# A change to a kernel

A Trainium2 kernel in raw Bass. Each change is traced through the code before it is run; then its result is given, and at the end why.

## The inputs

From the reference program:

~~~python
D_MODEL = 1024
BATCH = 1
SEQ = 512
DEPTH = 1
HY_WIDTH = 512
HY_GROUPS = 8
HY_ORDER = 2
HY_EMB = 33
HY_BANDS = (HY_EMB - 1) // 2
HY_FILT_HIDDEN = 64
HY_FAST_DECAY = 0.3
HY_SLOW_DECAY = 1.5
HY_DECAY_TARGET = 1e-2
HY_MAX_DECAY = math.log(HY_DECAY_TARGET) / HY_FAST_DECAY
HY_MIN_DECAY = math.log(HY_DECAY_TARGET) / HY_SLOW_DECAY
HY_COLS = 3 * HY_WIDTH
RW_WIDTH = 512
RW_HEAD = 64
RW_HEADS = RW_WIDTH // RW_HEAD
RW_LORA_W = 64
RW_LORA_A = 64
RW_LORA_G = 128
RW_GN_EPS = 64e-5
RW_SIZES = [RW_WIDTH, RW_WIDTH, RW_WIDTH, RW_LORA_W, RW_LORA_W, RW_LORA_A, RW_LORA_A, RW_LORA_G]
RW_OFFSETS = [sum(RW_SIZES[:i + 1]) for i in range(len(RW_SIZES) - 1)]
RW_COLS = sum(RW_SIZES)
GATE_COLS = 2 * D_MODEL
IN_COLS = HY_COLS + RW_COLS + GATE_COLS
FFN_HIDDEN = ((8 * D_MODEL + 3 * 256 - 1) // (3 * 256)) * 256
DN_ALPHA = (2.0 * DEPTH) ** 0.25
DN_BETA = (8.0 * DEPTH) ** -0.25
LN_EPS = 1e-5
DEPTH_2 = 2
N_MIXERS = 2
MLA_HEADS = 8
MLA_Q_LORA = 256
MLA_V = 128
def setup_inputs(seed=0):
    out = dict(first_inputs(seed))
    for name, value in second_inputs(seed + 1).items():
        if name != "x":
            out[name + "_2"] = value
    return out
def setup_inputs(seed=0):
    import zlib
    import numpy as np
    out = dict(_drawn_inputs(seed))
    spreads = {}
    factors = {'hy_conv_b': 8.0,
     'hy_filt_b1': 5.184,
     'hy_filt_b2': 4.902,
     'hy_filt_b3': 3.768,
     'hy_sin_freq': 8.0,
     'rw_w2': 6.246,
     'rw_a0': 8.0,
     'rw_a2': 2.994,
     'rw_k_k': 8.0,
     'rw_k_a': 6.172,
     'rw_gn_w': 8.0,
     'rw_gn_b': 8.0,
     'ln1_b': 2.724,
     'ln2_b': 2.877,
     'mla_q_norm_2': 8.0,
     'mla_kv_norm_2': 8.0,
     'hgrn_lb_logits_2': 8.0,
     'hgrn_out_norm_2': 5.924}
    for name, (base, spread) in spreads.items():
        noise = np.random.default_rng([zlib.crc32(name.encode()), seed]).standard_normal(out[name].shape)
        drawn = base * np.exp(spread * noise) if base else spread * noise
        out[name] = __import__('jax').numpy.asarray(drawn.astype(out[name].dtype))
    for name, factor in factors.items():
        out[name] = (out[name] * factor).astype(out[name].dtype)
    return out
~~~

## The kernel

This version passes the check below. Parts that the changes do not touch are left out, as marked.

~~~python
import math
from contextlib import ExitStack
import numpy as np
import concourse.bass as bass
from concourse import mybir
ALU = mybir.AluOpType
ACT = mybir.ActivationFunctionType
F32 = mybir.dt.float32
F32R = mybir.dt.float32r
I32 = mybir.dt.int32
U32 = mybir.dt.uint32
P = 128
SEQ, D = 512, 1024
TT, DT = SEQ // P, D // P
HYW, RWW = 512, 512
HALF = SEQ // 2
HT = 4
FFN = 2816
FT = FFN // P
RC = 64
# ... lines 21 to 23 left out
LEVELS = 7
# ... lines 25 to 30 stand in the diff
TWO_PI = 2.0 * math.pi
# ... lines 32 to 72 left out
    row, to = i[:, None] % RC, i[None, :RC]
# ... lines 74 to 77 left out
    lev = []
# ... lines 79 to 99 left out
        right = np.tile((np.arange(P // 2) // m)[None, :], (1, TT))
# ... lines 101 to 103 left out
def build(nc, t, c, out):
    with ExitStack() as ctx:
        def sb(name, shape, dt=F32):
            return ctx.enter_context(nc.sbuf_tensor(name, shape, dt))
        def sem(name):
            return ctx.enter_context(nc.semaphore(name))
# ... lines 110 to 117 left out
        def wait(eng, s, value):
            if not (isinstance(value, int) and value <= 0):
                eng.wait_ge(s, value)
# ... lines 121 to 135 left out
        STAGE = SMALL + 7 * P
# ... lines 137 to 147 left out
        xhi, xlo = (place(f"x_by_channel_{n}", STAGE + k * DT * SEQ, [P, DT, SEQ], F32R) for k, n in enumerate(("hi", "lo")))
        yhT, yrT = (place(f"{n}_out_by_channel", STAGE + LATE + k * HT * SEQ, [P, HT, SEQ])[:, :, :]
                    for k, n in enumerate(("hyena", "rwkv")))
        PS = ctx.enter_context(nc.psum_tensor("psum_banks", [P, 8, 512], F32))
# ... lines 152 to 165 left out
        half_mu = par[:, N1:N1 + PAR1["rw_mu"][1]]
        assert N1 + PAR1["rw_mu"][1] <= P
        def col(name, j=0, n=1):
            at = PAR1[name][0] if name in PAR1 else P + PAR2[name][0]
            return par[:, at + j:at + j + n]
# ... lines 171 to 173 left out
        chunks_done = sem("chunks_done")
# ... lines 175 to 182 left out
        parts = []
# ... lines 184 to 188 left out
        def load_chunk(sp, base, i, j, src, view=None):
            n = base + SLOTS * i + j
            wait(sp, lo_done, n - SLOTS + 1)
            slot = (base + j) % SLOTS
            dst = ring[:, slot, :] if view is None else view(ring[:, slot, :])
            sp.dma_start(dst, src).then_inc(weights_in[slot], 16)
        def split_high(act, base, i, j):
            at = base + j
            n = at + SLOTS * i
            if isinstance(n, int) and n >= chunk[0]:
                return
            act.wait_ge(weights_in[at % SLOTS], 16 * (i + at // SLOTS + 1))
            wait(act, chunks_done, n - SPLITS + 1)
            nc.scalar.activation(whi[:, at % SPLITS, :], ring[:, at % SLOTS, :], ACT.Copy).then_inc(hi_done, 1)
# ... lines 203 to 205 left out
        def split_low(pool, first, end):
            def one(n, j):
                pool.wait_ge(hi_done, n + 1)
                nc.gpsimd.tensor_tensor(wlo[:, j % SPLITS, :], ring[:, j % SLOTS, :], whi[:, j % SPLITS, :].bitcast(F32),
                                        ALU.subtract).then_inc(lo_done, 1)
            rounds = (end - first) // SLOTS
            for i in rolled(pool, rounds):
                for j in range(SLOTS):
                    one(SLOTS * i + first + j, first + j)
            for n in range(first + SLOTS * rounds, end):
                one(n, n)
        def chunk_split(pe, base, i, j):
            pe.wait_ge(lo_done, base + SLOTS * i + j + 1)
            return whi[:, (base + j) % SPLITS, :], wlo[:, (base + j) % SPLITS, :]
        def kview(w, kt=DT):
# ... lines 221 to 226 left out
        def columns(bank, w, act_, kt=DT):
            wh, wl = (kview(p_, kt) for p_ in w)
            for k in range(kt):
                last = products(bank, (wh[:, k, :], wl[:, k, :]), (act_[0][:, k, :], act_[1][:, k, :]), k == 0, k == kt - 1)
            return last
# ... lines 232 to 252 left out
        def stage_setup():
            par_step = sem("param_step")
            ROWS_CLEAR, TURNED, READY = 1, 2, 3
# ... lines 256 to 269 left out
            def sp(e):
                load_x(e, 0)
                load_x(e, 1)
                load_chunk(e, 0, 0, 0, w[:, :, bass.ts(0, P)], kview)
                load_x(e, 2)
                load_x(e, 3)
                load_chunk(e, 0, 0, 1, w[:, :, bass.ts(1, P)], kview)
                e.wait_ge(par_step, ROWS_CLEAR)
                for row in rows[EARLY_ROWS:]:
                    load_row(e, *row)
                for dst, name in ((ones, "ones"), (half_ones, "half_ones")):
                    e.dma_start(dst[:, :], c[name]).then_inc(params_in, 16)
            def act(e):
                e.dma_start(ident[:, :], c["ident"]).then_inc(consts_in, 16)
                e.wait_ge(par_step, ROWS_CLEAR)
                for row in rows[:EARLY_ROWS]:
                    load_row(e, *row)
                turn_x_high(e, 0)
                turn_x_high(e, 1)
                split_high(e, 0, 0, 0)
                turn_x_high(e, 2)
                turn_x_high(e, 3)
                split_high(e, 0, 0, 1)
# ... lines 293 to 315 left out
        def stage_hyena(params):
            a = Area("hyena", end=LATE)
            vh = a(12, SEQ)
            dft = a(2, 2, 2, HALF)
            H = a(2, 2, 2, 2, HYW)
            filt = a(2, 2, TT, HYW)
            Z = x[:, :, :].rearrange("p t (h c) -> p (t h) c", h=2).rearrange("p (f m r) c -> p f m r c", f=2, m=2)
            fw4, window = (x[:, 2 * k:2 * k + 2, :].rearrange("p t (h c) -> p (t h) c", h=2) for k in range(2))
# ... lines 324 to 329 stand in the diff
            ztm = [ztm0, filt[:, 1, 0]]
            idft = filt[:, 0, 1].rearrange("p (r f) c -> p r f c", r=2)
            Eb, Mb = (z.rearrange("p (f r) c -> p f r c", f=2) for z in (yhT, yrT))
# ... lines 333 to 341 left out
            spec, spec_read, even_kept, h1_kept = (sem(n) for n in (
                "half_spectrum", "half_spectrum_read", "even_half_kept", "second_filter_kept"))
            pool_step, pool_done = sem("hy_pool_step"), sem("hy_pool_done")
            y_spec, y_back = sem("y_spectrum"), sem("y_back")
            base = chunk[0]
# ... lines 347 to 352 stand in the diff
                load(2)
# ... lines 354 to 375 left out
            def act(e):
# ... lines 377 to 392 left out
                for ft in range(2):
                    e.wait_ge(spec_read, ft + 1)
                    keep_even(e, 1, ft)
# ... lines 396 to 410 stand in the diff
                for ch in range(HT):
                    e.wait_ge(z_turned, HT * o + ch + 1)
                    nc.scalar.activation(ztm[o][:, :, ch * P:(ch + 1) * P], PS[:, turned_bank(o, ch), :].rearrange("p (k c) -> p k c", k=TT),
                                         ACT.Copy).then_inc(ztm_ready, 1)
# ... lines 415 to 421 left out
            def half_spectrum(ft, re_rows, im_rows):
# ... lines 423 to 429 stand in the diff
                for r in range(2):
# ... lines 431 to 434 left out
            def pe(e):
                mm = nc.tensor.matmul
                for n in range(12):
# ... lines 438 to 463 left out
                    if 7 <= n < 11:
# ... lines 465 to 471 left out
                        for k in range(TT):
                            h, first = k % 2, 2 * P * (k % 2) + k // 2
# ... lines 474 to 482 stand in the diff
                    half_spectrum(ft, ztm[0], ztm[0])
                e.wait_ge(rows_ready, SUMS_READY[1])
# ... lines 485 to 494 stand in the diff
                for ch in range(HT + 2):
# ... lines 496 to 499 left out
                    if ch >= 2:
                        e.wait_ge(rows_ready, Z_READY[ch - 2])
                        turn_z(e, 1, ch - 2)
# ... lines 503 to 512 stand in the diff
                            last.then_inc(y_back, 1)
# ... lines 514 to 519 left out
            def dve(e):
# ... lines 521 to 523 left out
                for n in range(12):
# ... lines 525 to 546 left out
                    if n in (9, 11):
# ... lines 548 to 550 left out
                        link(v.tensor_tensor(sums[o], fwd, bwd, ALU.add))
# ... lines 552 to 558 stand in the diff
                    v.tensor_tensor(Hp[0][:, ft], Eb[:, ft], odd_half(ft), ALU.add)
                    link(v.tensor_tensor(Hm[0][:, ft], Eb[:, ft], odd_half(ft), ALU.subtract))
                    e.sem_inc(spec_read, 1)
# ... lines 562 to 593 left out
# ... lines 594 to 599 stand in the diff
                    even, odd = H[:, 1, ft, 0], H[:, 1, ft, 1]
# ... lines 601 to 607 stand in the diff
            link(v.tensor_scalar(R, R, ROUND, None, ALU.subtract))
# ... lines 609 to 622 stand in the diff
            kv_split = a.at
            sig, rate, G, E0 = (a(2, SEQ) for _ in range(4))
# ... lines 625 to 632 stand in the diff
            b = Area("rwkv_table", at=0, end=TT * D, first=XTOK)
# ... lines 634 to 641 left out
# ... lines 642 to 650 stand in the diff
# ... lines 651 to 656 left out
# ... lines 657 to 662 stand in the diff
            BOTH += [("f", 15)]
            HA, HB, HC, HD = (PS[:, n, :] for n in range(4, 8))
            by_ck = lambda z: z.rearrange("p h (t c) -> p t h c", t=TT)
# ... lines 666 to 671 stand in the diff
                return (ht * LV + lev) * 2 + d + 1
            def unit(tt, p):
                return TT * p + tt
            def other_half(h, p):
                return hf_(h if p else 1 - h)
# ... lines 677 to 687 left out
            def beside(ht, n, front, post, early):
                todo = steps_of(ht)
                at = lambda m: -(-m * len(todo) // (4 * LV))
                for kind, k, h in todo[at(n):at(n + 1)]:
                    if kind == "y":
                        early(k)
                    else:
# ... lines 695 to 720 stand in the diff
                        s.activation(ur[12], ur[12], ACT.Tanh).then_inc(lora_act, 1)
                        s.activation(ur[14], ur[14], ACT.Sigmoid).then_inc(lora_act, 1)
                    begin(i, front)
                for ht in range(HT):
                    for n, (bank, dst) in enumerate(zip(TURNED, (Bt[:, 0], Kt[:, 0], At[:, 0], Bt[:, 1], Kt[:, 1], At[:, 1], Vt))):
                        e.wait_ge(turned, 7 * ht + n + 1)
# ... lines 727 to 734 stand in the diff
                        i = len(order) - 1
                        split_high(e, base, i // SLOTS, i % SLOTS + SPLITS)
                    for lev in range(LV):
                        for d in range(2):
                            e.wait_ge(a_done, step_of(ht, lev, d))
                            s.activation(by_bank(Am[:, d]), PS[:, 2 * d:2 * d + 2, 0:256], ACT.Copy).then_inc(a_kept, 1)
# ... lines 741 to 753 stand in the diff
                    s.activation(yo.rearrange("p (t h c) -> p t h c", t=TT, h=2), by_ck(PS[:, 0:2, 0:256]),
                                 ACT.Copy).then_inc(ya_kept, 1)
# ... lines 756 to 827 left out
            def front_pe(e, ht, k):
                cs = slice(ht * P, (ht + 1) * P)
                if k in (0, 3):
                    if k == 0:
# ... lines 832 to 838 stand in the diff
                        r = slice(64 * d, 64 * d + 64)
                        wide((HA, HB)[d], (a2 if k else w2)[r, cs], ur[13 if k else 12][r, :]).then_inc(lora, 1)
# ... lines 841 to 848 left out
                elif k == 12:
                    e.wait_ge(bonus_in, ht + 1)
                    e.wait_ge(kk_step, key_norm(ht, "roots"))
                    wide(HA, half_ones[:, :], ur[HT + ht]).then_inc(bonus_done, 1)
# ... lines 853 to 859 stand in the diff
# ... lines 860 to 865 left out
            def pe(e):
                mm, tr = nc.tensor.matmul, nc.tensor.transpose
# ... lines 868 to 875 stand in the diff
                    AR = AR2[:, ht % 2]
                    wait(e, ya_kept, ht)
                    def turn(n, src):
                        bank = TURNED[n]
# ... lines 880 to 888 left out
                    for d in range(2):
# ... lines 890 to 893 left out
                        for tt in range(TT):
                            for h in range(2):
                                last = mm(PS[hf_(1 - h), TURNED[3 * d + 2], hf_(tt)], AR[0:RC, d, tt, 0, hf_(h)], ident[0:RC, 0:RC], start=True, stop=True)
# ... lines 897 to 907 stand in the diff
# ... lines 908 to 944 left out
                    for lev in range(LV):
                        for d in range(2):
                            if lev:
# ... lines 948 to 954 stand in the diff
                                if lev + 1 < LV:
                                    last_t = inverse_step(d, 0, tt, "T", X, Am)
                                inverse_step(d, 0, tt, "X", Am, X)
                            if lev + 1 < LV:
# ... lines 959 to 961 left out
                                e.wait_ge(t_done, (ht * (LV - 1) + lev) * 2 + d + 1)
# ... lines 963 to 1005 stand in the diff
                            for p, h, r in quads:
                                lhs, rhs = ((U0[hf_(h), d, unit(tt, p), :], Mb) if n % 2 == 0 else (Vt[hf_(h), tt, r], Mk))
# ... lines 1008 to 1013 stand in the diff
                        else:
                            e.wait_ge(s_kept, (NRC - 2) * ht + step - 1)
# ... lines 1016 to 1022 left out
# ... lines 1023 to 1033 stand in the diff
                    for ck in range(NRC):
# ... lines 1035 to 1120 left out
            def dve(e):
# ... lines 1122 to 1126 left out
                def late(ht, *steps):
                    if ht + 1 < HT:
                        for k in steps:
                            front(ht + 1, k)
# ... lines 1131 to 1137 stand in the diff
                    if n == 5:
# ... lines 1139 to 1142 left out
                for ht in range(HT):
                    AR, ends = AR2[:, ht % 2], ends2[:, ht % 2]
                    wait(e, preset, 2 * ht)
                    for d in range(2):
# ... lines 1147 to 1150 left out
                        for tt in range(0, TT, 2):
                            n = (ht * 2 + d) * TT + tt
# ... lines 1153 to 1159 stand in the diff
                            at_x = banks.rearrange("p (t b) c -> p t (b c)", t=2)[:, :, 320:704].rearrange("p t (q c) -> p t q c", q=2)
# ... lines 1161 to 1167 stand in the diff
                            if lev + 1 < LV:
                                ts_ = half(by_bank(T[:, d]), lev, d)
# ... lines 1170 to 1185 stand in the diff
                    for step in range(1, NRC - 1):
                        e.wait_ge(s_done, (NRC - 2) * ht + step)
                        e.wait_ge(maps_kept, 4 * ht + 4)
                        for d in range(2):
                            ck = NRC - 1 - step if d else step
                            ins = v.scalar_tensor_tensor(St[:, d, ck, :], PS[:, 2 + d, 0:RC],
                                                         ends[:, d, ck:ck + 1], St[:, d, ck, :], ALU.mult, ALU.add)
                        ins.then_inc(s_kept, 1)
# ... lines 1194 to 1200 stand in the diff
                    e.wait_ge(yb_done, ht + 1)
                    v.tensor_tensor(yo, yo, PS[:, 6, :], ALU.add).then_inc(y_step, 1)
# ... lines 1203 to 1268 left out
            def sp(e):
                for m in range(SLOTS):
                    load(e, m)
                may = {n: (s, v) for n, s, v in tail["x_may_come"]}
                load_x(e, 0, may["channels"])
                load_x(e, 1, may["masked"])
                load_x(e, 2, may["levels"], may["masked"])
                for m in range(SLOTS, SLOTS + 2):
                    load(e, m)
                load_x(e, 3, may["gate"], may["maps"])
                for m in range(SLOTS + 2, 3 * DT):
                    load(e, m)
# ... lines 1281 to 1425 left out
            def sp(e):
                full = kt // SLOTS
                for i in rolled(e, full):
                    for j in range(SLOTS):
                        load_chunk(e, base, i, j, rows[bass.ds(SLOTS * i + j, 1), :, :].rearrange("o p c -> (o p) c"))
                for j in range(kt - SLOTS * full):
                    load_chunk(e, base, full, j, rows[SLOTS * full + j])
# ... lines 1433 to 1436 left out
            def act(e):
                for k in range(body - SPLITS):
                    chunk_done(e, base, k // SLOTS, k % SLOTS)
                for k in range(body, body + SPLITS):
                    n = base + k
                    e.wait_ge(weights_in[n % SLOTS], 16 * (n // SLOTS + 1))
                    nc.scalar.activation(slot_of(k)[0], ring[:, n % SLOTS, :], ACT.Copy).then_inc(hi_done, 1)
                for k in range(body + SPLITS, kt):
                    n = base + k
                    e.wait_ge(weights_in[n % SLOTS], 16 * (n // SLOTS + 1))
                    e.wait_ge(chunks_done, n - TAIL + 1)
                    nc.scalar.activation(slot_of(k)[0], ring[:, n % SLOTS, :], ACT.Copy).then_inc(hi_done, 1)
# ... lines 1449 to 1641 left out
            def sp(e):
                for i, h in pairs(e):
                    load_chunk(e, base, i, 2 * h, g[:, :, bass.ds((2 * i + h) * P, P)], kview)
                    load_chunk(e, base, i, 2 * h + 1, u[:, :, bass.ds((2 * i + h) * P + ucol, P)], kview)
# ... lines 1646 to 1692 left out
        def stage_mla(ahead):
# ... lines 1694 to 1863 left out
            def exponential(e, n):
                N = (units[n][1] + 1) * P
# ... lines 1866 to 1872 left out
            def keep_pt(e, n):
                N = (units[n][1] + 1) * P
# ... lines 1875 to 2091 left out
            def sp(e):
                for k in range(DT + 2):
                    load_chunk(e, base, k // SLOTS, k % SLOTS, gate_rows[k] if k < DT else proj_rows[k - DT])
# ... lines 2095 to 2147 left out
                    last = tile(e, (xhi, xlo), k, ahead["order"][0], DT, tt, w)
# ... lines 2149 to 2222 left out
        def stage_hgrn():
# ... lines 2224 to 2256 left out
            F_, Q_, G_, V_ = range(4)
# ... lines 2258 to 2263 left out
            HALF_SEQ = SEQ // 2
# ... lines 2265 to 2279 left out
            def sp(e):
                for n, (h, j) in enumerate(ORDER):
                    at = h * P + COLS[j]
                    load_chunk(e, base, n // SLOTS, n % SLOTS, w[:, :, at:at + P], kview)
# ... lines 2284 to 2456 left out
            def gram(e, h, lev):
# ... lines 2458 to 2460 left out
                for tt in range(TT):
                    ts_ = slice(tt * P, (tt + 1) * P)
                    if lev:
                        X_ = Xx[:, n % 2, ts_]
# ... lines 2465 to 2678 left out
# ... lines 2679 to 2686 stand in the diff
        ahead = stage_norm(t["ffn_w_down"][0], hT, FT, ALPHA1, t["ln2_w"][0], t["ln2_b"][0], starts=hidden_starts)
        oT = stage_mla(ahead)
        ahead = stage_norm(t["mla_w_o_2"][0], oT, DT, ALPHA2, t["ln_mix_g_2"][0], t["ln_mix_b_2"][0])
        second_ffn(0, ahead)
        oT, seam = stage_hgrn()
        ahead = stage_norm(t["hgrn_w_o_2"][0], oT, DT, ALPHA2, t["ln_mix_g_2"][1], t["ln_mix_b_2"][1], seam=seam)
# ... lines 2693 to 2765 left out
~~~

## The check

Each version is built for the chip and then run in the instruction-level simulator with its race detector on. The run must end, and the outputs must be finite and agree with the reference within bounds. A version can fail by a data race, a semaphore race, a deadlock, NaN or inf, wrong values, a read of memory that it has not written, or a refusal by the build. The simulator fills memory that was never written with NaN and refuses most reads of bytes that still belong to an earlier tile.

## Change 1, to the kernel above

~~~diff
--- before.py
+++ after.py
@@ -25,6 +25,7 @@
 SLOTS = 4
 SPLITS = 2
 TAIL = 4
+HELD = 4
 ALPHA1 = 2.0 ** 0.25
 ALPHA2 = 4.0 ** 0.25
 LN_EPS, RMS_EPS, GN_EPS = 1e-5, 1e-6, 64e-5
@@ -324,6 +325,7 @@
             scratch = H[:, 0].rearrange("p f m r c -> p (f m r) c")
             feats, hid, arg, rnd, fw = (scratch[:, i, :] for i in range(5))
             skip_row = scratch[0:1, 5:7, :]
+            raw = a(HELD, SEQ)
             H1 = H[:, 1].rearrange("p f m r c -> p (f m r) c")
             sums, ztm0 = [H1[:, 0:4, :], filt[:, 0, 0]], H1[:, 4:8, :]
             diffs = [filt[:, 0, 1], filt[:, 1, 1]]
@@ -347,6 +349,8 @@
             chunk[0] += 12
             w = tiles_of(t["w_in"][0])
             half_ = lambda h: slice(64 * h, 64 * h + 64)
+            spec_banks = lambda ft, odd: PS[:, 4 * (1 - ft) + 2 * odd:4 * (1 - ft) + 2 * odd + 2, :]
+            ahead_kept = sem("ahead_tile_kept")
             def sp(e):
                 def load(n):
                     load_chunk(e, base, n // SLOTS, n % SLOTS, w[:, :, bass.ts(n, P)], kview)
@@ -396,15 +400,28 @@
                 for ft in range(2):
                     for odd in range(2):
                         e.wait_ge(spec, spec_no(2, ft, odd))
-                        ins = s.activation(H[:, 1, ft, odd], PS[:, 4 * ft + 2 * odd:4 * ft + 2 * odd + 2, :], ACT.Copy)
+                        ins = s.activation(H[:, 1, ft, odd], spec_banks(ft, odd), ACT.Copy)
                     ins.then_inc(h1_kept, 1)
+                keep_ahead(e, 0)
                 keep_turned(e, 1)
                 e.wait_ge(y_spec, 2)
                 for ft in range(2):
                     keep_even(e, 3, ft)
+                for n in range(1, HELD):
+                    keep_ahead(e, n)
+            def keep_ahead(e, n):
+                m = 12 + n
+                e.wait_ge(chunks_done, base + m + 1)
+                nc.scalar.activation(raw[:, n, :], PS[:, ahead_bank(n), :], ACT.Copy).then_inc(ahead_kept, 1)
+                split_high(e, base, m // SLOTS, m % SLOTS + SPLITS)
             def keep_even(e, which, ft):
                 e.wait_ge(spec, spec_no(which, ft, 0))
-                nc.scalar.activation(Eb[:, ft], PS[:, 4 * ft:4 * ft + 2, :], ACT.Copy).then_inc(even_kept, 1)
+                nc.scalar.activation(Eb[:, ft], spec_banks(ft, 0), ACT.Copy).then_inc(even_kept, 1)
+            def ahead_bank(n):
+                return (4, 4, 5, 6)[n]
+            def ahead(e, n):
+                m = 12 + n
+                columns(PS[:, ahead_bank(n), :], chunk_split(e, base, m // SLOTS, m % SLOTS), (xhi, xlo)).then_inc(chunks_done, 1)
             def turned_bank(o, ch):
                 return 2 * ch if o else 4 + (ch + 1) % 4
             def keep_turned(e, o):
@@ -423,7 +440,7 @@
                 for odd in range(2):
                     for r, rows in enumerate((re_rows, im_rows)):
                         for k in range(2):
-                            last = nc.tensor.matmul(PS[:, 4 * ft + 2 * odd + r, :], dft[:, r, odd, k, ft * P:(ft + 1) * P],
+                            last = nc.tensor.matmul(spec_banks(ft, odd)[:, r, :], dft[:, r, odd, k, ft * P:(ft + 1) * P],
                                                     rows[:, 2 * odd + k, :], start=(k == 0), stop=(k == 1))
                     last.then_inc(spec, 1)
             def back(o, ch, odd, ft):
@@ -474,9 +491,10 @@
                             mm(PS[:, 4 + k, :], hid[half_(h), first:first + 2 * P - 1:2], fw4[half_(h), q, :], start=True,
                                stop=True).then_inc(f_rows, 1)
                 e.wait_ge(rows_ready, SUMS_READY[0])
-                e.wait_ge(hy_tile_free, 12)
                 e.wait_ge(f_rows_free, 16)
                 for ft in range(2):
+                    if ft:
+                        e.wait_ge(hy_tile_free, 12)
                     half_spectrum(ft, sums[0], diffs[0])
                 for ft in range(2):
                     e.wait_ge(spec_read, ft + 1)
@@ -485,10 +503,14 @@
                 for ft in range(2):
                     e.wait_ge(spec_read, ft + 3)
                     half_spectrum(ft, sums[1], diffs[1])
+                e.wait_ge(h1_kept, 1)
+                ahead(e, 0)
                 e.wait_ge(y_spec, 1)
                 e.wait_ge(tables_in, 128)
+                e.wait_ge(h1_kept, 2)
                 for ch in range(HT):
-                    e.wait_ge(h1_kept, ch // 2 + 1)
+                    if ch == HT // 2:
+                        e.wait_ge(ahead_kept, 1)
                     for odd in range(2):
                         back(0, ch, odd, 0)
                 e.wait_ge(y_spec, 2)
@@ -503,10 +525,15 @@
                 e.wait_ge(ztm_ready, 2 * HT)
                 for ft in range(2):
                     half_spectrum(ft, ztm[1], ztm[1])
+                e.wait_ge(spec_read, 5)
+                for n in range(1, HELD):
+                    ahead(e, n)
                 for ft in range(2):
                     e.wait_ge(y_spec, 3 + ft)
                     e.wait_ge(spec_read, 6)
                     for ch in range(HT):
+                        if ch == HT // 2:
+                            e.wait_ge(ahead_kept, HELD)
                         for odd in range(2):
                             last = back(1, ch, odd, ft)
                         if ft:
@@ -552,7 +579,7 @@
                         link(v.tensor_tensor(sums[o][0:1, 0, :], sums[o][0:1, 0, :], skip_row[:, o, :], ALU.add))
                         link(v.tensor_tensor(diffs[o], fwd, bwd, ALU.subtract))
                         e.sem_inc(rows_ready, 1)
-                odd_half = lambda ft: PS[:, 4 * ft + 2:4 * ft + 4, :]
+                odd_half = lambda ft: spec_banks(ft, 1)
                 for ft in range(2):
                     e.wait_ge(even_kept, ft + 1)
                     e.wait_ge(spec, spec_no(0, ft, 1))
@@ -594,6 +621,8 @@
             def pool(e):
                 g = nc.gpsimd
                 step = Chain(e, pool_step)
+                e.wait_ge(spec_read, 1)
+                split_low(e, base + 12, base + 14)
                 e.wait_ge(h1_kept, 2)
                 e.wait_ge(y_spec, 2)
                 for ft in range(2):
@@ -601,7 +630,11 @@
                     step(g.tensor_tensor(Hm[1][:, ft], even, odd, ALU.subtract))
                     step(g.tensor_tensor(even, even, odd, ALU.add))
                 e.sem_inc(pool_done, 1)
-            parts.append(dict(sp=sp, act=act, pe=pe, dve=dve, pool=pool, chunks=base + 12, starts=True))
+                split_low(e, base + 14, base + 12 + HELD)
+                e.wait_ge(y_spec, 4)
+                split_low(e, base + 12 + HELD, base + 14 + HELD)
+            parts.append(dict(sp=sp, act=act, pe=pe, dve=dve, pool=pool, chunks=base + 12, end=base + 14 + HELD, starts=True))
+            return raw, (y_back, 2 * HT)
         dve_count, act_count, pool_count = [0], [0], [0]
         def reduce_angle(v, link, A, R):
             link(v.tensor_scalar(R, A, 1.0 / TWO_PI, ROUND, ALU.mult, ALU.add))
@@ -609,14 +642,15 @@
             for part in (PI_HI, PI_MID, PI_LO):
                 link(v.scalar_tensor_tensor(A, R, -part, A, ALU.mult, ALU.add))
             link(v.tensor_scalar(A, A, PI_CLAMP, -PI_CLAMP, ALU.min, ALU.max))
-        def stage_rwkv():
+        def stage_rwkv(raw, x_read):
             DECAY = math.exp(-0.5)
             LV = 5
             tail = {}
             a = Area("rwkv", at=0, end=LATE)
-            M4 = a(2, 2 * TT, 4, RC)
-            LT, Mb, L2, Mk = (M4[:, :, :, n, :] for n in range(4))
-            X, T, LTm = a(2, 2 * TT, RC), a(2, 2 * TT, RC), a(2, 4, 4, RC)
+            M5 = a(2, 2 * TT, 5, RC)
+            LT, Mb, L2, Mk, Bt = (M5[:, :, :, n, :] for n in range(5))
+            MbBt = M5[:, :, :, 1::3, :]
+            X, T, Kt = a(2, 2 * TT, RC), a(2, 2 * TT, RC), a(2, TT, P)
             assert a.at == XT
             kv_inner = a(11, SEQ)
             ur = [yrT[:, n, :] for n in range(HT)] + [kv_inner[:, n, :] for n in range(11)]
@@ -625,8 +659,9 @@
             AR2 = a(2, 2, TT, 2 * P).rearrange("p z d t (m c) -> p z d t m c", m=2)
             Bc, Kc = a(2, SEQ), a(2, SEQ)
             Am = a(2, 2 * TT, RC)
-            Bt, Kt, At, Vt = a(2, TT, P), a(2, TT, P), a(2, TT, P), a(TT, P)
-            Z0, U0, Wt, St = (a(2, 2 * TT, RC) for _ in range(4))
+            Vt, LTm = a(TT, P), a(2, 4, 4, RC)
+            Z0At, U0Wt, St = a(2, 2, 2 * TT, RC), a(2, 2, 2 * TT, RC), a(2, 2 * TT, RC)
+            Z0, At, U0, Wt = (z[:, :, n] for z in (Z0At, U0Wt) for n in range(2))
             Mi = Z0
             kraw, ksq, kk, yo, ysq = (a(SEQ) for _ in range(5))
             ends2, n8, v8, omka = a(2, 2, NRC), a(2 * TT), a(2 * TT), a(HT)
@@ -642,9 +677,9 @@
             turned, by_token, gram, gram_kept = (sem(n) for n in ("rw_turned", "rw_by_token", "rw_gram", "rw_gram_kept"))
             lm, a_done, a_kept, inv_done, inv_kept = (sem(n) for n in (
                 "level_masked", "level_a", "level_a_kept", "inverse_step", "inverse_kept"))
-            zu_done, zu_kept, w_kept = (sem(n) for n in ("z_and_uw_sums", "z_and_u_kept", "w_kept"))
-            maps_done, maps_kept, wm_done, r_kept = (sem(n) for n in (
-                "state_maps", "state_maps_kept", "read_maps", "read_maps_kept"))
+            zu_done, zu_kept, w_kept = (sem(n) for n in ("z_and_uw_sums", "z_and_first_uw_kept", "second_uw_kept"))
+            maps_done, maps_kept, r_kept = (sem(n) for n in (
+                "state_and_read_maps", "state_maps_kept", "read_maps_kept"))
             s_done, s_kept, ya_done, ya_kept, yb_done = (sem(n) for n in (
                 "state_sum", "state_kept", "rw_y_inner", "rw_y_inner_kept", "rw_y_state"))
             rw_scaled = sem("rw_tile_scaled")
@@ -657,6 +692,7 @@
             order = [12, 13, 14] + [g * HT + ht for ht in range(HT) for g in range(3)]
             TURNED = (3, 4, 5, 0, 1, 2, 6)
             FRONT = [("f", k) for k in range(24)]
+            BEGIN = (0, 3, 5, 9, 12, 15, 18, 20, 22, 24)
             BOTH = [("f", 0), ("f", 1)]
             for k in range(12):
                 BOTH += [("p", k)] + [("f", f) for f in {4: (6, 7)}.get(k, (k + 2 + (k > 4),))]
@@ -666,6 +702,10 @@
             hf_ = lambda n: slice(RC * n, RC * n + RC)
             def after(h, name):
                 return len(POST) * h + POST.index(name) + 1
+            def tile_sums(n):
+                return raw[:, n, :] if n < HELD else PS[:, n % 4, :]
+            def solved(d):
+                return U0Wt[:, d].rearrange("p z (q t) c -> p q z (t c)", q=2)
             def key_norm(h, name):
                 return len(KK) * h + KK.index(name) + 1
             def step_of(ht, lev, d):
@@ -695,26 +735,30 @@
                         (front if kind == "f" else post)(h, k)
             def begin(i, front):
                 if i >= 6:
-                    for _, k in FRONT[3 * (i - 6):3 * (i - 5)]:
+                    for _, k in FRONT[BEGIN[i - 6]:BEGIN[i - 5]]:
                         front(0, k)
-            def sp(e):
-                for n, tile in enumerate(order):
-                    load_chunk(e, base, n // SLOTS, n % SLOTS, w[:, :, 3 * HYW + tile * P:3 * HYW + (tile + 1) * P], kview)
-            def act(e):
-                s = nc.scalar
+            def load_tables(e):
+                e.wait_ge(*x_read)
                 for dst, src in ((masks, c["rw_mask"].rearrange("m p c -> p m c")), (first, c["rw_first"].rearrange("m p c -> p m c")),
                                  (levels, c["rw_level"].rearrange("m p c -> p m c")), (id64, c["rw_ident"]),
                                  (restart, c["restart"][0]),
                                  (w2, t["rw_w2"][0].rearrange("d r c -> (d r) c")),
                                  (a2, t["rw_a2"][0].rearrange("d r c -> (d r) c")), (g2, t["rw_g2"][0])):
                     e.dma_start(dst, src).then_inc(rw_in, 16)
+            def sp(e):
+                for n, tile in enumerate(order):
+                    if n == HELD + SLOTS + 1:
+                        load_tables(e)
+                    load_chunk(e, base, n // SLOTS, n % SLOTS, w[:, :, 3 * HYW + tile * P:3 * HYW + (tile + 1) * P], kview)
+            def act(e):
+                s = nc.scalar
                 front = lambda ht, k: front_act(e, ht, k)
                 post = lambda ht, k: post_act(e, ht, k)
                 early = lambda k: tail["high"](e, k)
                 for i, tile in enumerate(order):
                     e.wait_ge(chunks_done, base + i + 1)
-                    s.activation(ur[tile], PS[:, i % 4, :], ACT.Identity, scale=col("rw_mu", tile)).then_inc(rw_scaled, 1)
-                    if i < len(order) - 1:
+                    s.activation(ur[tile], tile_sums(i), ACT.Identity, scale=col("rw_mu", tile)).then_inc(rw_scaled, 1)
+                    if HELD <= i < len(order) - 1:
                         split_high(e, base, i // SLOTS, i % SLOTS + SPLITS)
                     if i == 4:
                         e.wait_ge(rw_used, 3)
@@ -727,8 +771,11 @@
                         wait(e, yb_done, ht)
                         if n in (2, 5):
                             for p, src in enumerate((PS[:, bank, 0:256], PS[:, 7, 256 * (n // 5):256 * (n // 5) + 256])):
-                                ins = s.activation(dst[:, :, hf_(p)], src.rearrange("p (t c) -> p t c", t=TT), ACT.Copy)
+                                ins = s.activation(dst[:, TT * p:TT * p + TT, :], src.rearrange("p (t c) -> p t c", t=TT), ACT.Copy)
                             ins.then_inc(by_token, 1)
+                        elif n in (0, 3):
+                            s.activation(dst.rearrange("p (q t) c -> p t q c", q=2), PS[:, bank, :].rearrange("p (t q c) -> p t q c", t=TT, q=2),
+                                         ACT.Copy).then_inc(by_token, 1)
                         else:
                             s.activation(dst, PS[:, bank, :].rearrange("p (t c) -> p t c", t=TT), ACT.Copy).then_inc(by_token, 1)
                     if ht == 0:
@@ -741,13 +788,14 @@
                             for z in range(2 if lev == d == 0 else 0):
                                 e.wait_ge(zu_done, 4 * ht + z + 1)
                                 s.activation(by_bank(Z0[:, z]), PS[:, 4 + 2 * z:6 + 2 * z, 0:256], ACT.Copy).then_inc(zu_kept, 1)
-                            beside(ht, 4 * lev + d, front, post, early)
-                        for d in range(2):
+                            if lev:
+                                beside(ht, 4 * lev + d, front, post, early)
+                        for d in range(0 if lev else -2, 2):
                             beside(ht, 4 * lev + 2 + d, front, post, early)
-                    for d in range(2):
-                        e.wait_ge(zu_done, 4 * ht + d + 3)
-                        s.activation(by_bank(U0[:, d]), PS[:, 2 * d:2 * d + 2, 0:256], ACT.Copy).then_inc(zu_kept, 1)
+                    e.wait_ge(zu_done, 4 * ht + 3)
+                    s.activation(solved(0), PS[:, 0:2, :].rearrange("p q (z c) -> p q z c", z=2), ACT.Copy).then_inc(zu_kept, 1)
                     if ht + 1 < HT:
+                        e.wait_ge(zu_done, 4 * ht + 4)
                         presets(e)
                     e.wait_ge(ya_done, ht + 1)
                     wait(e, y_step, after(ht - 1, "end"))
@@ -832,7 +880,7 @@
                         e.wait_ge(rw_in, 128)
                         e.wait_ge(lora_act, 2)
                         wait(e, chan_ready, 2 * ht)
-                        wait(e, zu_kept, 4 * ht - 2)
+                        wait(e, zu_kept, 3 * ht - 1)
                     else:
                         e.wait_ge(sigs, 4 * ht + 2)
                     for d in range(2):
@@ -853,7 +901,7 @@
             def post_pe(e, ht, k):
                 if k == 0:
                     e.wait_ge(y_step, after(ht, "sum"))
-                    e.wait_ge(zu_kept, 4 * min(ht + 2, HT) - 2)
+                    e.wait_ge(zu_kept, 3 * min(ht + 2, HT) - 1)
                     wide(HC, half_ones[:, :], yo).then_inc(y_step, 1)
                 elif k == 2:
                     wide(HD, g2[:, ht * P:(ht + 1) * P], ur[14]).then_inc(gate_done, 1)
@@ -868,8 +916,9 @@
                 front = lambda ht, k: front_pe(e, ht, k)
                 post = lambda ht, k: post_pe(e, ht, k)
                 early = lambda k: None
-                for n in range(15):
-                    wait(e, rw_used, n - 3)
+                for n in range(HELD, 15):
+                    if n >= HELD + SLOTS:
+                        e.wait_ge(rw_used, n - 3)
                     columns(PS[:, n % 4, :], chunk_split(e, base, n // SLOTS, n % SLOTS), (xhi, xlo)).then_inc(chunks_done, 1)
                     begin(n, front)
                 for ht in range(HT):
@@ -897,11 +946,13 @@
                         last.then_inc(turned, 1)
                     wait(e, y_step, after(ht - 1, "sum"))
                     turn(6, ur[2 * HT + ht])
-                    e.wait_ge(by_token, 7 * (ht + 1))
+                    e.wait_ge(by_token, 7 * ht + 6)
                     for d in range(2):
                         for tt in range(TT):
                             n = (ht * 2 + d) * TT + tt
                             bk = 2 * (n % 4)
+                            if n % 8 == 3:
+                                e.wait_ge(by_token, 7 * (ht + 1))
                             if n % 8 >= 4:
                                 e.wait_ge(gram_kept, n - 3)
                             tiles = [(p, h, slice(64 * p, 64 * p + 64), slice(tt * P + RC * h, tt * P + RC * h + RC))
@@ -948,7 +999,8 @@
                                 e.wait_ge(inv_kept, step_of(ht, lev - 1, d))
                             if lev or d:
                                 level_a(lev, d)
-                            beside(ht, 4 * lev + d, front, post, early)
+                            if lev:
+                                beside(ht, 4 * lev + d, front, post, early)
                         for d in range(2):
                             e.wait_ge(a_kept, step_of(ht, lev, d))
                             for tt in range(TT):
@@ -963,43 +1015,40 @@
                             for tt in range(TT):
                                 last = inverse_step(d, 1, tt, "X", Am, X)
                             last.then_inc(inv_done, 1)
-                            beside(ht, 4 * lev + 2 + d, front, post, early)
+                            for n in range(2 * d, 2 * d + 2) if lev == 0 else (2 + d,):
+                                beside(ht, 4 * lev + n, front, post, early)
+                    two = lambda bank: bank.rearrange("p (z t c) -> p z t c", z=2, t=TT)
+                    for d in range(2):
+                        e.wait_ge(inv_kept, step_of(ht, LV - 1, d))
+                        e.wait_ge(zu_kept, 3 * ht + d + 1)
+                        for tt in range(TT):
+                            for p in range(2):
+                                for h in range(2):
+                                    b = other_half(h, p)
+                                    last = mm(two(PS[hf_(h), 2 * d + p, :])[:, :, tt, :], X[b, d, unit(tt, p), :],
+                                              Z0At[b, d, :, unit(tt, p), :], start=True, stop=True)
+                        last.then_inc(zu_done, 1)
                     wait(e, y_step, after(ht - 1, "end"))
                     e.wait_ge(front_read, min(ht + 2, HT))
-                    for d in range(2):
-                        e.wait_ge(inv_kept, step_of(ht, LV - 1, d))
-                        e.wait_ge(zu_kept, 4 * ht + d + 1)
-                        for tt in range(TT):
-                            for bank, rhs in ((2 * d, Z0), (4 + 2 * d, At)):
-                                for p in range(2):
-                                    for h in range(2):
-                                        b = other_half(h, p)
-                                        right = rhs[b, d, unit(tt, p), :] if rhs is Z0 else rhs[b, d, tt, 64 * p:64 * p + 64]
-                                        last = mm(PS[hf_(h), bank + p, hf_(tt)], X[b, d, unit(tt, p), :], right, start=True, stop=True)
-                        last.then_inc(zu_done, 1)
                     quads = [(p, h, slice(64 * p, 64 * p + 64)) for p in range(2) for h in range(2)]
                     for d in range(2):
-                        e.wait_ge(w_kept, 2 * ht + d + 1)
+                        if d:
+                            e.wait_ge(w_kept, ht + 1)
+                        else:
+                            e.wait_ge(zu_kept, 3 * ht + 3)
                         for tt in range(TT):
                             for p, h, r in quads:
-                                last = mm(PS[r, 4 + 2 * d + h, tt * RC:(tt + 1) * RC], Wt[hf_(h), d, unit(tt, p), :],
-                                          Bt[hf_(h), d, tt, r], start=True, stop=True)
+                                last = mm(two(PS[r, 4 + 2 * d + h, :])[:, :, tt, :], Wt[hf_(h), d, unit(tt, p), :],
+                                          MbBt[hf_(h), d, unit(tt, p), :, :], start=True, stop=True)
                         last.then_inc(maps_done, 1)
-                        e.wait_ge(zu_kept, 4 * ht + d + 3)
                         for tt in range(TT):
                             for p, h, r in quads:
                                 mm(PS[r, 2 * d + h, tt * RC:(tt + 1) * RC], Kt[hf_(h), d, tt, r], Vt[hf_(h), tt, r], start=True,
                                    stop=False)
                             for p, h, r in quads:
-                                last = mm(PS[r, 2 * d + h, tt * RC:(tt + 1) * RC], Bt[hf_(h), d, tt, r],
+                                last = mm(PS[r, 2 * d + h, tt * RC:(tt + 1) * RC], Bt[hf_(h), d, unit(tt, p), :],
                                           U0[hf_(h), d, unit(tt, p), :], start=False, stop=True)
                         last.then_inc(maps_done, 1)
-                    def read_maps(d):
-                        for tt in range(TT):
-                            for p, h, r in quads:
-                                last = mm(PS[r, 4 + 2 * d + h, tt * RC:(tt + 1) * RC], Wt[hf_(h), d, unit(tt, p), :],
-                                          Mb[hf_(h), d, unit(tt, p), :], start=True, stop=True)
-                        last.then_inc(wm_done, 1)
                     def inner(tt):
                         for n in range(4):
                             d = n // 2
@@ -1008,6 +1057,8 @@
                                 last = mm(PS[r, h, tt * RC:(tt + 1) * RC], lhs, rhs[hf_(h), d, unit(tt, p), :],
                                           start=(n == 0), stop=(n == 3))
                         return last
+                    e.wait_ge(maps_kept, 4 * ht + 2)
+                    inner(0)
                     for step in range(1, NRC - 1):
                         if step == 1:
                             e.wait_ge(maps_kept, 4 * ht + 4)
@@ -1023,11 +1074,9 @@
                         if step == 5 and ht == HT - 1:
                             e.wait_ge(r_kept, 2 * HT)
                             post(ht, 2)
-                        if step < 3:
-                            read_maps(step - 1)
-                        else:
-                            last = inner(step - 3)
-                            if step - 3 == TT - 1:
+                        if step < TT:
+                            last = inner(step)
+                            if step == TT - 1:
                                 last.then_inc(ya_done, 1)
                     e.wait_ge(s_kept, (NRC - 2) * (ht + 1))
                     e.wait_ge(r_kept, 2 * ht + 2)
@@ -1131,7 +1180,7 @@
                 link(v.tensor_scalar(omka, col("rw_k_a", 0, HT), -1.0, 1.0, ALU.mult, ALU.add))
                 for n, tile in enumerate(order):
                     e.wait_ge(rw_scaled, n + 1)
-                    u, bank, factor = ur[tile], PS[:, n % 4, :], half_mu[:, tile:tile + 1]
+                    u, bank, factor = ur[tile], tile_sums(n), half_mu[:, tile:tile + 1]
                     link(v.scalar_tensor_tensor(u[:, 1:SEQ], bank[:, 0:SEQ - 1], factor, u[:, 1:SEQ], ALU.mult, ALU.add))
                     link(v.scalar_tensor_tensor(u[:, 0:SEQ - 1], bank[:, 1:SEQ], factor, u[:, 0:SEQ - 1], ALU.mult, ALU.add))
                     e.sem_inc(rw_used, 1)
@@ -1153,7 +1202,7 @@
                             bk = 2 * (n % 4)
                             two, banks = slice(tt, tt + 2), PS[:, bk:bk + 4, :]
                             e.wait_ge(gram, n + 2)
-                            by_unit = M4[:, d].rearrange("p (q t) k c -> p t q (k c)", q=2)[:, two]
+                            by_unit = M5[:, d, :, 0:4, :].rearrange("p (q t) k c -> p t q (k c)", q=2)[:, two]
                             v.tensor_tensor(by_unit, banks[:, :, 0:2 * P].rearrange("p (t q) c -> p t q c", q=2), mask, ALU.mult)
                             v.copy_predicated(heads(T)[:, two], four(first[:, 1 - d, :]),
                                               banks[:, :, 2 * P:2 * P + RC].rearrange("p (t q) c -> p t q c", q=2))
@@ -1161,7 +1210,8 @@
                             v.copy_predicated(heads(X)[:, two], four(first[:, d, :]), at_x[:, :, :, 0:RC]).then_inc(gram_kept, 2)
                     for lev in range(LV):
                         for d in range(2):
-                            beside(ht, 4 * lev + d, front, post, early)
+                            if lev:
+                                beside(ht, 4 * lev + d, front, post, early)
                         for d in range(2):
                             e.wait_ge(inv_done, step_of(ht, lev, d))
                             banks = PS[:, 2 * d:2 * d + 2, :]
@@ -1170,16 +1220,16 @@
                                 v.tensor_tensor(ts_, ts_, half(banks[:, :, 0:256], lev, d), ALU.add)
                             xs = half(by_bank(X[:, d]), lev, d, 1)
                             v.tensor_tensor(xs, xs, half(banks[:, ::-1, 256:512], lev, d, 1), ALU.add).then_inc(inv_kept, 1)
-                            beside(ht, 4 * lev + 2 + d, front, post, early)
-                    for d in range(2):
-                        e.wait_ge(zu_done, 4 * ht + d + 3)
-                        v.tensor_copy(by_bank(Wt[:, d]), PS[:, 4 + 2 * d:6 + 2 * d, 0:256]).then_inc(w_kept, 1)
+                            for n in range(2 * d, 2 * d + 2) if lev == 0 else (2 + d,):
+                                beside(ht, 4 * lev + n, front, post, early)
+                    e.wait_ge(zu_done, 4 * ht + 4)
+                    v.tensor_copy(solved(1), PS[:, 2:4, :].rearrange("p q (z c) -> p q z c", z=2)).then_inc(w_kept, 1)
                     late(ht, 16, 17, 18)
                     chunks_ = lambda z: z.rearrange("p (t h) c -> p t h c", t=TT)
                     for d in range(2):
                         e.wait_ge(maps_done, 4 * ht + 2 * d + 1)
                         one = id64.rearrange("p (a b c) -> p a b c", a=1, b=1).broadcast_to([P, TT, 2, RC])
-                        v.tensor_tensor(chunks_(Mi[:, d]), one, by_ck(PS[:, 4 + 2 * d:6 + 2 * d, 0:256]), ALU.add).then_inc(maps_kept, 1)
+                        v.tensor_tensor(chunks_(Mi[:, d]), one, by_ck(PS[:, 4 + 2 * d:6 + 2 * d, 256:512]), ALU.add).then_inc(maps_kept, 1)
                         e.wait_ge(maps_done, 4 * ht + 2 * d + 2)
                         fall = ends[:, d, :].rearrange("p (t h o) -> p t h o", t=TT, o=1).broadcast_to([P, TT, 2, RC])
                         v.tensor_tensor(chunks_(St[:, d]), by_ck(PS[:, 2 * d:2 * d + 2, 0:256]), fall, ALU.mult).then_inc(maps_kept, 1)
@@ -1194,7 +1244,6 @@
                         late(ht, *{1: (19,), 4: (20,), 5: (21,), 6: (22, 23)}.get(step, ()))
                         if step in (2, 3):
                             d = step - 2
-                            e.wait_ge(wm_done, 2 * ht + d + 1)
                             rd = AR[:, d, :, 1, :].rearrange("p t (h c) -> p t h c", h=2)
                             v.tensor_tensor(rd, rd, by_ck(PS[:, 4 + 2 * d:6 + 2 * d, 0:256]), ALU.add).then_inc(r_kept, 1)
                     e.wait_ge(ya_kept, ht + 1)
@@ -2679,8 +2728,7 @@
             return oT, seam
         out_written = sem("out_written")
         params = stage_setup()
-        stage_hyena(params)
-        tail = stage_rwkv()
+        tail = stage_rwkv(*stage_hyena(params))
         mixT, mix_starts = stage_mix(tail)
         ahead = stage_norm(t["w_o"][0], mixT, DT, ALPHA1, t["ln1_w"][0], t["ln1_b"][0], x_waits=64, starts=mix_starts)
         hT, hidden_starts = stage_ffn_hidden(t["ffn_w_gate"][0], t["ffn_w_up"][0], 0, ahead)
~~~

### Trace

1. Hunks in order:
- HELD = 4; `raw = a(HELD, SEQ)` in the hyena area.
- `spec_banks` puts frequency tile 0 in banks 4–7 and tile 1 in 0–3; new semaphore `ahead_kept`.
- `keep_ahead`, `ahead`, `ahead_bank` = (4,4,5,6): four RWKV tiles are computed inside hyena. PE waits there are rearranged.
- Pool splits chunks 12–17 in hyena; the part gains `end`; `raw` and `(y_back, 8)` are returned.
- RWKV layout: M5 holds Bt, Z0At and U0Wt are paired, LTm and Vt move.
- Table DMAs go to SP; `tile_sums`, `BEGIN`, `beside` order, by_token, zu_kept, w_kept and maps_done counts change; `read_maps` and `wm_done` go.

2. Does bank swapping break the first spectrum? ft=0 now takes banks 4–7, last used by `PS[:, 4 + k, :]`, and `f_rows_free` 16 precedes it. ft=1 takes banks 0–3, where projection tiles sit, and `if ft: e.wait_ge(hy_tile_free, 12)` precedes that. The printed readers `odd_half`, `keep_even` and the h1 copy all use `spec_banks`.

3. Is bank 4 free for `ahead(0)`? It follows `h1_kept` 1, after which both halves of the second filter's ft=0, banks 4–7, are copied. `back(0, ch)` for ch 0,1 needs banks 0–3, now behind `h1_kept` 2; ch 2 waits `ahead_kept` 1. Before `ahead(1..3)`, `spec_read` 5 follows the ft=0 reads of the last spectrum, so banks 4–7 are read out. `back(1, 2)` waits `ahead_kept` 4. Closed.

4. Can the chunk pipeline lock? Take base 0. ACT split 12 and 13 in unprinted earlier lines, since RWKV's own calls start at i+2 = 14. `keep_ahead(n)` with m = 12..15 splits 14..17: m=14 gives i=3, j=4, at=4, slot 0, value 16·(3+1+1)=80, the fifth load of slot 0. RWKV resumes at i=4, chunk 18, so none is missed or doubled.
- Pool: 12,13 after `spec_read` 1; 14,15 after the filter work; 16,17 after `y_spec` 4.
- PE `ahead(2)` needs lo_done 15; chunk 14's high half came from `keep_ahead(0)`. `ahead(3)` needs lo_done 16; chunk 15's high half follows `ahead(1)`. Neither needs `y_spec` 4.
- `pool_done` is raised before split 14, so DVE is not held by it.
No cycle appears in the printed lines. How the driver uses `end`, and how `rolled` treats zero rounds, is left out.

5. Can SP stall? `load_tables` stands before n=9. Chunk 20 (n=8) wants lo_done 17, which Pool supplies by itself. Then `y_back` 8 arrives from hyena's PE. PE first needs `rw_in` 128 in front step 0, at tile 6. Eight DMAs times 16 is 128. The DMAs overwrite x, whose Z is last read by `back(1)`, and the final `y_back` increment rides on those matmuls; the Trainium skill's TensorE page says matmuls complete in program order.

6. Who owns `raw`'s bytes? The hyena area appears to start after xhi/xlo (8192 words). Then 6144+2048+8192+8192 = 24576 puts raw at 32768..34816. RWKV: 8192+5632+4096+4096+2048+1024+512+2048+2048+2048+1024 = 32768, so kraw, ksq, kk and yo overlay raw. kraw comes from the mixed key tile, order index 4, which DVE mixes after tiles 0–3 have been read from raw. The overlay therefore arrives after the last raw read. M5+X+T+Kt = 5120+1024+1024+1024 = 8192, so the XT assertion holds.

7. Could ACT write `ur[12]` over vh while hyena's DVE still reads it, now that chunks_done is already high? The earlier version issued table DMAs onto x at the very start of RWKV's ACT with no printed wait, while PE's last `back` reads of Z follow ACT's last hyena copy. A stage boundary in left-out driver lines must hold ACT there. That same boundary covers `ur[12]`, ACT's own raw reads, and bank 0 for tile 4. The line itself is not printed.

8. Tiles 4–7 use banks 0–3 without waits; tile 8 waits `rw_used` 5, when bank 0's tile 4 has been consumed. `BEGIN` has ten entries for i=6..14 and covers 24 steps, none earlier than before.

9. Layout: Bt is written with `(q t) c -> p t q c`, At by `TT * p`; both give unit TT·p+tt. `1::3` picks indices 1 and 4, Mb and Bt. The gram mask writes k 0..3, contiguous within a unit, and leaves Bt alone.

10. Gram starts at by_token 7·ht+6. Outstanding then is only Vt in bank 6; banks 6,7 are first written by gram at n%8==3, which waits for 7. Bank 7's halves were read with n=2 and 5. Closed.

11. Solve: output [64,2,64] goes to banks 2d+p, right side `Z0At[b, d, :, unit]`. Banks 2d,2d+1 are free after `inv_kept` of the last level. ht=0: zu_kept 1, 2 are Z, 3 is `solved(0)`; ht=3: 10, 11, 12. DVE copies d=1 into U0Wt and raises w_kept ht+1, awaited before d=1's maps. Both map waits also free banks 0,1 and 2,3. The moved waits `front_read` and y_step guard banks 4–7, which the solve no longer touches. front_pe's 3·ht−1 and post's 3·min(ht+2,HT)−1 both name the two Z copies.

12. Maps: z=0 is the read map (columns 0–255), z=1 the state map (256–511); DVE reads 256:512 for Mi and 0:256 for `rd`, matching. With wm_done gone, DVE has already waited for every maps_done of this ht. `inner(0)` overwrites banks 0,1 after maps_kept 4·ht+2, when St[0] has been taken. inner(1..3) run at steps 1..3, and ya_done comes at step 3. Mi overwrites Z0 only after the solve has finished.

13. Does the `beside` order agree? Level 0: PE runs 0,1 after d=0 and 2,3 after d=1; DVE the same; ACT 0..3 after both a_kept. PE's d=1 inverse needs a_kept d=1, which ACT gives before any of them. Front step 0 waits on Z copies that ACT made earlier. No cycle.

14. Forecast: every printed count and bank agrees. The riskiest new access is `ahead(1..3)` onto banks 4–6, closed by `e.wait_ge(spec_read, 5)` and `ahead_kept`, HELD. Residual doubt lies in the driver's unprinted boundary and its use of `end`. The change should pass.

Verdict before the run: it passes the check (chance of passing: 76 in 100).

### Result

The version passed the check. It also gave the right result on a Trainium2 chip.

## Why change 1 passed

A near version read memory that it had not written, or went out of bounds:

~~~text
RuntimeError: Attempt to read data for sbuf tensor rwkv_buffer_16_82 (id: 39) accessed memory that's potentially conflicting with
  - hyena_buffer_4_65 (line 142, 
~~~

From that version to this one:

~~~diff
--- before.py
+++ after.py
@@ -662,5 +662,5 @@
             Vt, LTm = a(TT, P), a(2, 4, 4, RC)
             Z0At, U0Wt, St = a(2, 2, 2 * TT, RC), a(2, 2, 2 * TT, RC), a(2, 2 * TT, RC)
-            (Z0, At), (U0, Wt) = ((z[:, :, n] for n in range(2)) for z in (Z0At, U0Wt))
+            Z0, At, U0, Wt = (z[:, :, n] for z in (Z0At, U0Wt) for n in range(2))
             Mi = Z0
             kraw, ksq, kk, yo, ysq = (a(SEQ) for _ in range(5))
~~~

The place it could most easily have broken is the naming of the paired buffers. The solve reads `Z0At[b, d, :, unit(tt, p), :]` directly, while ACT fills the halves through `Z0` and `At`. So those two names must be views of `Z0At`. The line `Z0, At, U0, Wt = (z[:, :, n] for z in (Z0At, U0Wt) for n in range(2))` is one flat generator: each slice is taken while `z` still names its own buffer.

The near version nested the generators. By Python's rules, unpacking exhausts the outer one first, so both inner ones run with `z` equal to `U0Wt`. `Z0` and `U0` then name one half, `At` and `Wt` the other, and `Z0At` is never written before the solve reads it.

The message fits. Counting `a(...)` calls from 1, `Z0At` is the sixteenth in rwkv (`rwkv_buffer_16`) and `filt` the fourth in hyena (`hyena_buffer_4`). In words, `Z0At` covers 27648 to 29696, inside `filt` at 24576 to 32768, if the hyena area starts at 8192, as step 6 assumes; its default start is not printed. The rule that refuses bytes of an earlier tile is the simulator's, as the message shows. The near version on a chip: not run.

The trace in hindsight. The forecast was right. Steps 9, 11 and 12 carried it: writes, solve reads and map columns use the same unit layout and halves. None of them checked that the names `Z0` and `At` bind to `Z0At`, the spot the near version broke.

Step 1 is false in listing `maps_done` among the counts that change: it still rises four times per `ht`, and DVE's waits on it are unchanged lines of the diff.

Step 5 is false in "which Pool supplies by itself": `lo_done` 17 is chunk 16's low part, which stands behind `e.wait_ge(y_spec, 4)` and needs ACT's `hi_done`. Nothing printed makes those wait on SP's later loads.

Left-out lines carried step 3 (`back` banks), step 4 (splits of 12 and 13, the driver's `end`), step 6 (area start, `kraw`'s source) and step 7 (stage boundary). The pass settles those doubts for this schedule.

To carry over. When separate buffers are merged into a pair and rebound by name through nested generators, expand the unpacking by hand and check that each name's writes land in the buffer that the combined read uses.
